# A change to a kernel

A Trainium2 kernel in raw Bass. Each change is traced through the code before it is run; then its result is given, and at the end why.

## The inputs

From the reference program:

~~~python
D_MODEL = 1024
BATCH = 1
SEQ = 512
DEPTH = 1
CHUNK = 64
MEM_LEN = 256
EPS = 1e-6
NEG = -1e30
FOX_HEAD_DIM = 64
D_FOX = 3 * D_MODEL // 4
FOX_HEADS = D_FOX // FOX_HEAD_DIM
Q_BLOCK = 128
D_S5 = 3 * D_MODEL // 4
S5_GROUP = 16
S5_GROUPS = D_S5 // S5_GROUP
S5_STATE = 64
D_MEM = D_MODEL // 2
MEM_HEADS = 4
MEM_HEAD_DIM = D_MEM // MEM_HEADS
N_BRANCH = 3
IN_SIZES = (D_FOX, D_FOX, D_FOX, FOX_HEADS, D_FOX,
            D_S5, D_S5,
            D_MEM, D_MEM,
            N_BRANCH * D_MODEL)
N_IN = sum(IN_SIZES)
DEPTH_2 = 2
HEAD_DIM = 64
A_Q_HEADS = 8
A_KV_HEADS = 2
B_GROUPS = ((128, 1), (512, 4), (2048, 16))
B_HEADS = 4
N_B = len(B_GROUPS)
D_FF = 4 * D_MODEL
GRID_W = 64
ROPE_THETA = 10000.0
A_Q_W = A_Q_HEADS * HEAD_DIM
A_KV_W = A_KV_HEADS * HEAD_DIM
B_W = B_HEADS * HEAD_DIM
IN_SIZES_2 = [A_Q_W, A_KV_W, A_KV_W] + [B_W] * (3 * N_B) + [D_MODEL, D_MODEL]
IN_W = sum(IN_SIZES_2)
IN_SPLITS = [int(v) for v in np.cumsum(IN_SIZES_2)[:-1]]
def setup_inputs(seed=0):
    out = dict(first_inputs(seed))
    for name, value in second_inputs(seed + 1).items():
        if name != "x":
            out[name + "_2"] = value
    return out
def setup_inputs(seed=0):
    import zlib
    import numpy as np
    out = dict(_drawn_inputs(seed))
    spreads = {}
    factors = {'g_norm': 8.0,
     'g_mem_norm': 8.0,
     'g_final': 2.84,
     'b_merge': 8.0,
     'lam_re': 64.0,
     'lam_im': 64.0,
     'log_step': 64.0,
     's5_b_re': 64.0,
     's5_b_im': 64.0,
     's5_c_re': 64.0,
     's5_c_im': 64.0,
     'b_glu': 8.0,
     'g_mix_2': 5.105,
     'q_norm_a_2': 8.0,
     'k_norm_a_2': 8.0,
     'q_norm_b_2': 8.0,
     'k_norm_b_2': 8.0}
    for name, (base, spread) in spreads.items():
        noise = np.random.default_rng([zlib.crc32(name.encode()), seed]).standard_normal(out[name].shape)
        drawn = base * np.exp(spread * noise) if base else spread * noise
        out[name] = __import__('jax').numpy.asarray(drawn.astype(out[name].dtype))
    for name, factor in factors.items():
        out[name] = (out[name] * factor).astype(out[name].dtype)
    return out
~~~

## The kernel

This version passes the check below. Parts that the changes do not touch are left out, as marked.

~~~python
import math
import numpy as np
import concourse.bass as bass
from concourse import mybir
F32 = mybir.dt.float32
F32R = mybir.dt.float32r
I32 = mybir.dt.int32
ALU = mybir.AluOpType
ACT = mybir.ActivationFunctionType
AX_X = mybir.AxisListType.X
P = 128
SEQ = 512
TT = SEQ // P
D = 1024
KD = D // P
EPS = 1e-6
NEG = -1e30
SLOTS = 3
HALVES = 4
SLAB_W = 256
# ... lines 21 to 26 left out
MEM, MEM_H, MEM_D = 256, 4, 128
# ... lines 28 to 30 left out
A_H, HD, B_H = 8, 64, 4
# ... lines 32 to 42 left out
    def __init__(self, sem):
        self.sem = sem
        self.total = 0
class Stage:
    def __init__(self, K, entry, tensor_entry):
        self.K = K
        self.entry = {e: entry for e in K.seen}
        if tensor_entry is not None:
            self.entry["tensor"] = tensor_entry
# ... lines 52 to 57 left out
        def _(e):
            for sem, value in self.entry[name].values():
                if self.K.seen[name].get(sem.name, 0) < value:
                    self.K.seen[name][sem.name] = value
                    e.wait_ge(sem, value)
            f(e)
# ... lines 64 to 71 left out
class Kit:
    def __init__(self, nc):
# ... lines 74 to 76 left out
        self.done = {}
        self.half_done = {}
        self.half_of = {}
        self.last = {}
        self.seen = {e: {} for e in ("sync", "tensor", "vector", "scalar")}
        self.rms_count = 0
        self.pool_turns = {}
        self.landings = {}
    def sig(self, name):
        if name not in self.signals:
            self.signals[name] = Signal(self.nc.alloc_semaphore(name))
        return self.signals[name]
    def link(self, engine, name, ins):
        s = self.sig(name)
        s.total += 1
        ins.then_inc(s.sem, 1)
        engine.wait_ge(s.sem, s.total)
    def stage(self, entry=None, tensor_entry=None):
        return Stage(self, dict(self.last if entry is None else entry), tensor_entry)
    def close(self, **last):
        for engine, signal in last.items():
            self.last[engine] = (signal.sem, signal.total)
# ... lines 99 to 101 left out
    def half(self, i, c):
# ... lines 103 to 109 left out
        while i in self.ada_slab:
            i += 1
        return i
    def slab_here(self, engine, i):
# ... lines 114 to 120 stand in the diff
        else:
            engine.wait_ge(self.sig("half_split").sem, self.half_of[key[0]] + min(key[1] + 1, 2))
    def weight_used(self, key, sem, value):
        if key[1] is None:
            self.done[key[0]] = (sem, value)
        else:
            for c in (0, 1) if key[1] == 2 else (key[1],):
                self.half_done[self.half_of[key[0]] + c] = (sem, value)
def load_weights(K, sp):
    for i, (src, _, _, _) in enumerate(K.slabs):
        if i >= SLOTS:
            j = i - SLOTS
            if K.slabs[j][3]:
                sp.wait_ge(K.sig("half_split").sem, K.half_of[j] + K.slabs[j][2] // P)
            else:
                sp.wait_ge(*K.done[j])
        landed = K.sig(f"slab_landed{i % SLOTS}").sem
        if len(src) == 1:
            sp.dma_start(K.slot(i), src[0]).then_inc(landed, 16)
        else:
            for s, part in enumerate(src):
                sp.dma_start(K.slot(i)[s * HD:(s + 1) * HD], part).then_inc(landed, 16)
def split_weights(K, pool):
    nc = K.nc
    hi_done, lo_done = K.sig("half_high"), K.sig("half_split")
# ... lines 146 to 156 stand in the diff
                pool.wait_ge(*K.half_done[j - HALVES])
            nc.gpsimd.tensor_scalar(hi, raw, 1.0, 1.0, ALU.mult, ALU.mult).then_inc(hi_done.sem, 1)
            pool.wait_ge(hi_done.sem, j + 1)
            nc.gpsimd.tensor_tensor(lo, raw, hi.bitcast(F32), ALU.subtract).then_inc(lo_done.sem, 1)
def plan_slabs(K, T):
    halves = 0
    landed = [0] * SLOTS
    K.first = {}
    def add(name, w, rows, col0, cols, split=True, part=None, pairs=False):
        nonlocal halves
        for c in range(0, cols, SLAB_W):
# ... lines 168 to 171 left out
            if pairs:
                half = (rows[1] - rows[0]) // 2
# ... lines 174 to 184 left out
    K.ada_after = {}
    K.ada_slab = {}
    n_ada = [0, 0]
    def ada(l):
# ... lines 189 to 192 left out
        last = len(K.slabs) - 1
        key = (last, 1) if K.slabs[last][3] else (last, None)
        K.ada_after[key] = len(K.slabs)
        K.ada_slab[len(K.slabs)] = (l, i)
        K.done[len(K.slabs)] = (K.sig("ada_scaled").sem, l * 24 + i + 1)
# ... lines 198 to 203 left out
    dm = (0, D)
# ... lines 205 to 219 left out
    for mp in range(4):
# ... lines 221 to 224 left out
    add_ada("out", T["w_out"][0], dm, 0, D, 0)
    for l in range(LAYERS):
        w2 = T["w_in_2"][l]
# ... lines 228 to 235 stand in the diff
            for c in range(4):
                if what == 1:
                    add(f"ff1{l}{kg}{c}", T["w_ff1_2"][l], dm, 0, FF, part=4 * kg + c)
# ... lines 239 to 250 left out
        ins = K.nc.scalar.activation(w[:, k, :], w[:, k, :], ACT.Copy, scale=K.c_act[:, k:k + 1])
# ... lines 252 to 267 left out
        ins = K.nc.tensor.matmul(K.ps[:, 7, 2 * (n % 2) + c:2 * (n % 2) + c + 1], K.ada_acc[:, n % 2, c * P:(c + 1) * P],
                                 K.ones[:, 0:1], start=True, stop=True)
# ... lines 270 to 276 left out
def tiles_stage(K, tiles, banks, act=None, dve=None, act_on=None, after=None, entry=None, arriving=None, tensor_entry=None):
    nc, ps = K.nc, K.ps
    made, taken, between = (K.sig(s) for s in ("tile_made", "tile_taken", "act_to_dve"))
    m0, t0, b0 = made.total, taken.total, between.total
    after = after or {}
    N = len(tiles)
# ... lines 283 to 289 left out
    for key, n in final.items():
        if key in K.ada_after:
# ... lines 292 to 295 left out
    both = act is not None and dve is not None
    on = [n for n in range(N) if act_on is None or act_on(n)]
    acted = lambda n: sum(1 for x in on if x <= n)
    def view(n):
        b = (n % bufs) * banks
        return ps[:, b:b + banks, :]
    with K.stage(entry, arriving[2] if arriving else tensor_entry) as block:
# ... lines 303 to 329 left out
            def _(e):
                for n in range(N):
                    for s in ada.get(n, []):
                        ada_scale(K, e, s)
        if act is not None:
            @block.scalar
            def _(e):
                j = 0
                for n in range(N):
                    if not both or n in on:
                        e.wait_ge(made.sem, m0 + n + 1)
                        if both and j >= 4:
                            e.wait_ge(taken.sem, t0 + on[j - 4] + 1)
                        act(e, n, view(n)).then_inc((between if both else taken).sem, 1)
# ... lines 344 to 346 left out
        if dve is not None:
            @block.vector
            def _(e):
                for n in range(N):
                    e.wait_ge(made.sem, m0 + n + 1)
                    if both:
                        e.wait_ge(between.sem, b0 + acted(n))
                    dve(e, n, view(n)).then_inc(taken.sem, 1)
# ... lines 355 to 362 left out
    if both:
        between.total += len(on)
        K.close(scalar=between)
    n_ada = sum(len(x) for x in ada.values())
    K.sig("ada_taken").total += n_ada
# ... lines 368 to 373 stand in the diff
    out = []
    for m in range(n_tiles):
        s = slab0
        for _ in range(m // 2):
            s = K.next_slab(s)
        c = (m % 2) * P
        if K.slabs[s][3]:
            hi, lo = K.half(s, m % 2)
            rh, rl = rhs
            pairs = [p for k in range(kt) for p in ((hi[:, k, :], rh[:, k, 0:n]), (hi[:, k, :], rl[:, k, 0:n]),
# ... lines 384 to 389 left out
def token_tiles(K, slab, x):
# ... lines 391 to 393 left out
    for t in range(TT):
        pairs = [p for k in range(KD) for p in ((xh[:, k, t * P:(t + 1) * P], hi[:, k, :]),
# ... lines 396 to 402 left out
    K.link(e, "dve_step", K.nc.vector.tensor_tensor(sq, x, x, ALU.mult))
    return K.nc.vector.tensor_tensor(K.sums, K.sums, sq, ALU.add)
def rms_stage(K, src, n, gain, dst, shift=None, summed=False):
# ... lines 406 to 432 left out
        def _(pe):
            for k in range(KS):
                if not summed:
                    pe.wait_ge(ready.sem, r0 + k + 1)
                nc.tensor.matmul(K.ps[:, 0, 0:n], K.ones, K.sums[:, 0:n] if summed else sq[:, k % 2, 0:n],
                                 start=(k == 0), stop=(k == KS - 1)).then_inc(used.sem, 1)
# ... lines 439 to 465 left out
    K.close(tensor=used)
    before = dict(K.last)
    K.close(scalar=root, vector=scaled)
    if pair:
        high.total += KD
# ... lines 471 to 477 stand in the diff
    S, M, X, I, Q, T, C, V, N = (K.sig(s) for s in names)
    s0, mm0, x0, i0, q0, t0, c0, v0, n0 = (g.total for g in (S, M, X, I, Q, T, C, V, N))
    U = len(steps)
# ... lines 481 to 499 stand in the diff
        w = steps[i]["width"]
        for u in range(2):
            x = probs[i % P_BUFS][:, u, 0:w]
            nc.gpsimd.tensor_scalar(x, x, K.rowrec[:, i % 4, u:u + 1], 1.0, ALU.mult, ALU.mult).then_inc(Q.sem, 1)
# ... lines 504 to 509 stand in the diff
                    w = st["width"]
                    if i >= S_BUFS:
                        pe.wait_ge(X.sem, x0 + 2 * (i - S_BUFS + 1))
                    for c, n in st["chunks"]:
                        for u in range(2):
                            lhsT, rhs = st["scores"](u, c, n)
                            ins = nc.tensor.matmul(s_view(i, u, w)[:, c:c + n], lhsT, rhs, start=True,
                                                   stop=st["diagonal"] is None or c + n < w)
                    if st["diagonal"] is not None:
                        for u in range(2):
# ... lines 520 to 541 stand in the diff
                    for u, b in order if st["apart"] else sorted(order):
                        ins = nc.tensor.matmul(st["place"](o_view(j), u), st["values"](u, b),
# ... lines 544 to 568 stand in the diff
                if i < U:
                    st = steps[i]
                    w = st["width"]
                    e.wait_ge(S.sem, s0 + i + 1)
# ... lines 573 to 575 left out
                    if st["bias"] is not None:
                        for u in range(2):
                            x = nc.vector.tensor_tensor_reduce(
                                out=s_view(i, u, w), in0=s_view(i, u, w), in1=st["bias"](u), scale=1.0, scalar=-3e38,
                                op0=ALU.add, op1=ALU.max, accum_out=K.rowmax[:, i % 4, u:u + 1])
# ... lines 581 to 587 stand in the diff
                    e.wait_ge(X.sem, x0 + 2 * (j + 1))
                    nc.vector.reciprocal(K.rowrec[:, j % 4, :], K.rowsum[:, j % 4, :]).then_inc(I.sem, 1)
                j = i - LAG - 2
                if 0 <= j < U:
# ... lines 592 to 603 stand in the diff
def exact_exp(K, e, out, x, t, n, p):
    v = K.nc.vector
    step = lambda ins: K.link(e, "dve_step", ins)
# ... lines 607 to 623 left out
    for part in (PI_1, PI_2, PI_3):
        step(v.scalar_tensor_tensor(x, t, -part, x, ALU.mult, ALU.add))
    step(v.tensor_scalar(x, x, -PI_TOP, PI_TOP, ALU.max, ALU.min))
def s5_stages(K, T):
    nc, R = K.nc, K.region
# ... lines 629 to 654 left out
    X = R("X", [P, G3, NC5], base + 8192)
# ... lines 656 to 660 left out
    w2 = w + 9216 + 2 * 8192 + 15360
    U = R("U", [P, G3, NC5], w2)
# ... lines 663 to 685 left out
    before = dict(K.last)
    loaded, ready, turned, acted = (K.sig(s) for s in ("s5_loaded", "s5_ready", "s5_turned", "s5_acted"))
# ... lines 688 to 691 left out
    l0, r0, t0, a0 = loaded.total, ready.total, turned.total, acted.total
# ... lines 693 to 777 left out
        def _(e):
            e.dma_start(K.scratch_x.rearrange("(t p) n -> p t n", p=P), K.xT[:, :, :]).then_inc(K.sig("x_away").sem, 16)
        @block.tensor
        def _(pe):
            pe.wait_ge(ready.sem, r0 + 2)
    tiles_stage(K, column_tiles(K, K.first["u"], 6, KD, K.hT), 1, act=u_act, entry=before)
    ut = K.sig("tile_taken")
    with K.stage(before) as block:
        @block.scalar
        def _(e):
            e.wait_ge(ut.sem, ut.total)
            e.dma_start(su.rearrange("(t p) n -> p t n", p=P), uP[:, :, :]).then_inc(K.sig("u_stored").sem, 16)
            e.wait_ge(ready.sem, r0 + 3)
            nc.scalar.activation(tB[:, :, :], tE[:, :, :], ACT.Sin).then_inc(acted.sem, 1)
            nc.scalar.activation(tC[:, :, :], tA[:, :, :], ACT.Sin).then_inc(acted.sem, 1)
# ... lines 793 to 797 left out
    K.close(vector=ready, tensor=turned, scalar=acted, loads=K.sig("u_stored"))
    for third in range(G5 // G3):
        s5_third(K, third, dict(pow_re=pow_re, pow_im=pow_im, angle8=angle8, mag8=mag8, C1=C1, C2=C2, bb1=bb1,
                                bb2=bb2, W=W, Bk=Bk, BkT=BkT, TT5=TT5, pad=pad, U=U, X=X, cosj=cosj, sinj=sinj,
                                rho=rho, t1=t1))
    K.close(loads=K.sig("y_stored"))
# ... lines 804 to 806 left out
        ga = K.sig("y_gelu")
        y0, g0 = yl.total, gd.total
        @block.vector
        def _(e):
            e.wait_ge(yl.sem, y0 + 32)
            for t in range(6):
                v.scalar_tensor_tensor(yP[:, t, :], uP[:, t, :], K.s5_d[:, t:t + 1], yP[:, t, :], ALU.mult,
                                       ALU.add).then_inc(gd.sem, 1)
        @block.scalar
        def _(e):
            e.dma_start(yP[:, :, :], sy.rearrange("(t p) n -> p t n", p=P)).then_inc(yl.sem, 16)
            e.dma_start(uP[:, :, :], su.rearrange("(t p) n -> p t n", p=P)).then_inc(yl.sem, 16)
            for t in range(6):
                e.wait_ge(gd.sem, g0 + t + 1)
                nc.scalar.activation(yP[:, t, :], yP[:, t, :], ACT.Gelu_apprx_tanh).then_inc(ga.sem, 1)
# ... lines 822 to 824 left out
    K.close(vector=gd, scalar=ga)
    tiles = []
# ... lines 827 to 833 left out
        K.link(e, "dve_step", v.scalar_tensor_tensor(th, th, 1.0, yP[:, n, :], ALU.add, ALU.mult))
# ... lines 835 to 837 left out
    tiles_stage(K, tiles, 1, act=glu_act, dve=glu_dve)
# ... lines 839 to 843 left out
    U, X, cosj, sinj, rho, t1 = (t[k] for k in ("U", "X", "cosj", "sinj", "rho", "t1"))
    a, b = third * G3, (third + 1) * G3
    ps = K.ps
    ld, dv, pe_, ac, tp = (K.sig(s) for s in ("third_loaded", "third_dve", "third_pe", "third_act", "toeplitz_laid"))
    l0, d0, p0, a0, tp0 = ld.total, dv.total, pe_.total, ac.total, tp.total
# ... lines 849 to 990 left out
    K.close(vector=gg, tensor=pe_, scalar=ac)
# ... lines 992 to 994 left out
    nc, R = K.nc, K.region
# ... lines 996 to 1001 left out
    at = {}
    r = 0
    for name, n in vec:
        at[name] = r
# ... lines 1006 to 1009 left out
        def _(sp):
            sp.dma_start(K.const[:, :], T["const_main"]).then_inc(ld.sem, 16)
            sp.dma_start(xn[:, :, :], T["x"][0].rearrange("(t p) d -> p t d", p=P)).then_inc(ld.sem, 16)
            for name, n in vec:
                a = T[name]
                a = a.rearrange("l (r n) -> (l r) n", n=P) if len(a.shape) == 2 else a.rearrange("(r n) -> r n", n=P)
                sp.dma_start(rows[at[name]:at[name] + n, 0, :], a).then_inc(ld.sem, 16)
            sp.dma_start(rows[0:96, 1, :], T["b_ada_2"].rearrange("l (r n) -> (l r) n", n=P)).then_inc(ld.sem, 16)
            sp.dma_start(K.b_forget[:, :], T["b_forget"].rearrange("l h -> h l")).then_inc(ld.sem, 16)
        @block.vector
        def _(e):
            v.memset(K.eps[:, :], EPS).then_inc(K.sig("eps_set").sem, 1)
    ld.total += 16 * (4 + len(vec))
    K.sig("eps_set").total += 1
    K.close(loads=ld, vector=K.sig("eps_set"))
    tiles = [[(0, P, 0, rows[0:n_rows, 0, :], None, None, True, True),
              (0, P, P, rows[0:96, 1, :], None, None, True, True)]]
    tiles += turn_tiles(lambda n, b: xn[:, b, n * P:(n + 1) * P], KD, TT)
    def take(e, n, ps):
        if n == 0:
            v.tensor_copy(K.cols[:, 0, 0:n_rows], ps[:, 0, 0:n_rows])
            return v.tensor_copy(K.cols[:, 1, 0:96], ps[:, 0, P:P + 96])
        return v.tensor_copy(K.xT[:, n - 1, :], ps[:, 0, :])
    tiles_stage(K, tiles, 1, dve=take)
    col = lambda name, n, off=0: K.cols[:, 0, at[name] + off:at[name] + off + n]
    K.g_norm, K.g_mem_norm, K.g_final = col("g_norm", 8), col("g_mem_norm", 8), col("g_final", 8)
    K.s5_d = col("s5_d", 6)
    K.g_mix = [col("g_mix_2", 8, 8 * l) for l in range(LAYERS)]
    K.g_mlp = [col("g_mlp_2", 8, 8 * l) for l in range(LAYERS)]
    K.c_col = col("c_2", 8)
    K.b_ada = [K.cols[:, 1, 48 * l:48 * l + 48] for l in range(LAYERS)]
# ... lines 1041 to 1043 left out
        def _(e):
            v.tensor_scalar(K.half_b_glu[:, :], col("b_glu", 6), 0.5, None, ALU.mult)
            v.tensor_scalar(K.half_b_merge[:, :], col("b_merge", 24), 0.5, None, ALU.mult).then_inc(ha.sem, 1)
        @block.scalar
        def _(e):
            nc.scalar.activation(K.c_act[:, :], K.c_col, ACT.Silu).then_inc(si.sem, 1)
    ha.total += 1
    si.total += 1
    K.close(vector=ha, scalar=si)
def fox_stages(K, T, away):
    nc, R = K.nc, K.region
# ... lines 1055 to 1060 left out
    causal = R("causal", [P, P], 95744)
    causal_half = R("causal_half", [P, P], 96256, mybir.dt.bfloat16)
    ident_half = R("ident_half", [P, P], 96512, mybir.dt.bfloat16)
    K.ident_half = ident_half[:, :]
    hT = K.hT
    s = K.first["f"]
    tiles = [[m[:5] + ((s, 2),) + m[6:] for m in t] for t in column_tiles(K, s, 1, KD, hT)]
    def f_act(e, n, ps):
        return nc.scalar.activation(fw[:, 0, :], ps[0:FOX_H, 0, :], ACT.Identity, bias=K.b_forget[:, 0:1])
    tiles_stage(K, tiles, 1, act=f_act)
    before = dict(K.last)
    K.sig("x_back").total += 16
    K.close(store=away, x_back=K.sig("x_back"))
# ... lines 1074 to 1076 left out
        def _(e):
            step = lambda i: K.link(e, "dve_step", i)
            step(v.tensor_scalar(fw[:, 1, :], fw[:, 0, :], 0.0, None, ALU.min))
            e.wait_ge(ln.sem, 1)
            step(v.tensor_tensor(fw[:, 1, :], fw[:, 1, :], fw[:, 2, :], ALU.subtract))
            step(v.memset(fw[:, 3, :], 1.0))
            step(v.tensor_tensor_scan(fw[:, 0, :], fw[:, 3, :], fw[:, 1, :], 0.0, ALU.mult, ALU.add))
            v.tensor_scalar(fw[:, 4, :], fw[:, 0, :], -1.0, None, ALU.mult).then_inc(sm.sem, 1)
        @block.scalar
        def _(e):
            step = lambda i: K.link(e, "act_step", i)
            step(nc.scalar.activation(fw[:, 2, :], fw[:, 0, :], ACT.Abs))
            step(nc.scalar.activation(fw[:, 2, :], fw[:, 2, :], ACT.Exp, scale=-1.0))
            nc.scalar.activation(fw[:, 2, :], fw[:, 2, :], ACT.Ln, bias=K.one[0:FOX_H, 0:1]).then_inc(ln.sem, 1)
            e.wait_ge(sm.sem, 1)
            e.dma_start(K.scratch_f, fw[:, 4, :]).then_inc(fr.sem, 16)
            e.dma_start(causal[:, :], T["const_causal"]).then_inc(fr.sem, 16)
            e.wait_ge(fr.sem, 32)
            rows = K.scratch_f.rearrange("(o h) n -> o (h n)", o=1).broadcast_to([P, FOX_H * SEQ])
            e.dma_start(forget[:, :, :].rearrange("p h n -> p (h n)"), rows).then_inc(fr.sem, 16)
# ... lines 1097 to 1099 left out
    K.close(vector=sm, scalar=ln)
    tiles = column_tiles(K, K.first["q"], 6, KD, hT) + column_tiles(K, K.first["k"], 6, KD, hT)
# ... lines 1102 to 1105 left out
    tiles_stage(K, tiles, 1, act=qk_act, tensor_entry=before)
    K.close(loads=K.sig("forget_rows"))
    tiles = []
# ... lines 1109 to 1113 left out
    tiles_stage(K, tiles, 1, dve=v_dve)
# ... lines 1115 to 1117 left out
        def _(e):
            v.tensor_copy(causal_half[:, :], causal[:, :])
            v.tensor_copy(ident_half[:, :], K.ident).then_inc(halves.sem, 1)
    halves.total += 1
    K.close(halves=halves)
    probs = R("fox_probs", [P, 3, 2, SEQ], 61440)
    turned = R("fox_turned", [P, 2, 2, SEQ], 87552)
    steps = []
# ... lines 1126 to 1146 left out
        t0, t1 = tmp[:, n % 4, 0, :], tmp[:, n % 4, 1, :]
        K.link(e, "dve_step", v.scalar_tensor_tensor(t1, t0, 1.0, ps[:, 0, :], ALU.add, ALU.mult))
        return v.scalar_tensor_tensor(y[:, n, :], y[:, n, :], 0.5, t1, ALU.mult, ALU.mult)
    tiles_stage(K, column_tiles(K, K.first[slab], n_tiles, KD, K.hT), 1, act=act, dve=dve)
def mem_stages(K, T):
    nc, R = K.nc, K.region
# ... lines 1153 to 1157 left out
    tiles = column_tiles(K, K.first["mk"], 4, KD, memT, n=MEM)
# ... lines 1159 to 1172 left out
    tiles_stage(K, tiles, 1, dve=dve)
    probs = R("mem_probs", [P, 3, 2, MEM], 40960)
    turned = R("mem_turned", [P, 2, 2, MEM], 49152)
    steps = []
# ... lines 1177 to 1189 left out
    tiles = []
    for mp in range(n_pairs):
        for b, (src, kt) in enumerate(branches):
# ... lines 1193 to 1201 left out
        mp, b, j = n // (2 * nb), n // 2 % nb, n % 2
# ... lines 1203 to 1209 left out
        t0, t1 = tmp[:, n % 4, 0, :], tmp[:, n % 4, 1, :]
        if b == 0:
            return v.scalar_tensor_tensor(merged[:, m, :], t0, 1.0, ps[:, 1, :], ALU.add, ALU.mult)
        K.link(e, "dve_step", v.scalar_tensor_tensor(t1, t0, 1.0, ps[:, 1, :], ALU.add, ALU.mult))
# ... lines 1214 to 1217 left out
        K.link(e, "dve_step", v.tensor_copy(parts[0][:, m, :], merged[:, m, :]))
        return v.tensor_tensor(parts[1][:, m, :], merged[:, m, :], parts[0][:, m, :].bitcast(F32), ALU.subtract)
    tiles_stage(K, merge_tiles(K, branches, 4, names), 2, act=act, dve=dve)
def block_one(K, T):
    nc, R = K.nc, K.region
    v = nc.vector
    K.y_s5 = R("y_s5", [P, 6, SEQ], 87552)
    K.y_fox = R("y_fox", [P, 6, SEQ], 75264)
# ... lines 1226 to 1231 left out
        def _(e):
            e.dma_start(away, K.y_s5[:, :, :]).then_inc(sv.sem, 16)
            e.dma_start(K.xT[:, :, :], K.scratch_x.rearrange("(t p) n -> p t n", p=P)).then_inc(K.sig("x_back").sem, 16)
# ... lines 1235 to 1240 left out
        def _(e):
            e.dma_start(memn[:, :, :], T["mem"][0].rearrange("(t p) d -> p t d", p=P)).then_inc(ml.sem, 16)
            e.dma_start(K.y_s5[:, :, :], away).then_inc(sr.sem, 16)
# ... lines 1244 to 1271 left out
def qkv_stage(K, l, rope, gn, arriving):
# ... lines 1273 to 1285 left out
    with K.stage() as block:
        @block.vector
        def _(e):
            e.wait_ge(rl.sem, r0 + 16 * 9)
            for i in range(8):
# ... lines 1291 to 1295 left out
                for lo in range(0, HD, 2 * half):
                    for x, y in ((lo, lo + half), (lo + half, lo)):
                        gs = gn[:, i, y:y + half].unsqueeze(1).broadcast_to([P, TT, half])
                        ins = v.scalar_tensor_tensor(TS[:, i, :, x:x + half], rope[:, a + 1, :, x:x + half], sc, gs,
# ... lines 1300 to 1307 left out
    MA, SQ, SU, RO, SC, DO, VT = (K.sig(s) for s in names)
# ... lines 1309 to 1315 left out
    with K.stage(before, arriving[2]) as block:
# ... lines 1317 to 1353 left out
        def _(e):
            for q, i in enumerate(qk_i):
# ... lines 1356 to 1364 left out
                if i == 2:
                    e.wait_ge(VT.sem, b["qkv_v_taken"] + 1)
# ... lines 1367 to 1371 left out
                x.then_inc(SC.sem, 1)
                e.wait_ge(SC.sem, b["qkv_scaled"] + q + 1)
                ix = QK[i]
                half = 16 if ix < 2 else 32
# ... lines 1376 to 1386 left out
                v.tensor_tensor(out, tv, B, ALU.add).then_inc(DO.sem, 1)
    MA.total += 12
    for s in (SQ, SU, RO, SC, DO):
        s.total += len(qk_i)
# ... lines 1391 to 1396 stand in the diff
    gains = K.gains
    ada = K.ada[:, l, :]
    ga, rl = K.sig("gains_ready"), K.sig("rope_loaded")
    rope = R(f"rope{l}", [P, 4, TT, HD], 0)
    gn = R(f"gn{l}", [P, 8, HD], 20480)
    with K.stage() as block:
        @block.vector
        def _(e):
            for i, (at, g) in enumerate(((8, K.g_mix[l]), (32, K.g_mlp[l]))):
                v.scalar_tensor_tensor(gains[:, i, :], ada[:, at:at + 8], 1.0, g, ALU.add, ALU.mult)
            v.tensor_scalar(gains[:, 2, :], ada[:, 16:24], 0.5, None, ALU.mult).then_inc(ga.sem, 1)
        @block.scalar
        def _(e):
            e.dma_start(rope[:, :, :, :], T["const_rope"].rearrange("p (a t d) -> p a t d", a=4, t=TT)
                        ).then_inc(rl.sem, 16)
            src = [T["q_norm_a_2"][l:l + 1, :], T["k_norm_a_2"][l:l + 1, :]]
            for gi in range(3):
                src += [T["q_norm_b_2"][l, gi:gi + 1, :], T["k_norm_b_2"][l, gi:gi + 1, :]]
            for i, a in enumerate(src):
                e.dma_start(gn[:, i, :], a.broadcast_to([P, HD])).then_inc(rl.sem, 16)
# ... lines 1417 to 1448 stand in the diff
    for j in range(4):
        for i in range(TT):
            def scores(u, c, n, j=j, i=i):
                rows = slice(u * HD, (u + 1) * HD)
                return aq[rows, j, i * P:(i + 1) * P], ak[rows, 0, c:c + n]
            def values(u, b):
# ... lines 1455 to 1462 stand in the diff
    turned = [R(f"turned_b{k}{l}", [P, 2, 768], at) for k, at in enumerate((0, 76800))]
    steps = []
    for h in range(B_H // 2):
        for i in range(TT):
# ... lines 1467 to 1473 left out
            def values(u, b, h=h, i=i):
                g, t = (0, b) if b < TT else (b - TT + 1, i)
                return bv[:, g, t, (2 * h + u) * HD:(2 * h + u + 1) * HD]
# ... lines 1477 to 1488 stand in the diff
    square = R(f"squared{l}", [P, 2, SEQ], 81920)
# ... lines 1490 to 1496 left out
    tiles, place, after, ended, made = [], [], {}, {}, 0
# ... lines 1498 to 1524 left out
def turn_back_stage(K):
    v = K.nc.vector
    K.xo = K.region("xo", [P, TT, D], 0)
    tiles = []
# ... lines 1529 to 1538 left out
        def _(sp):
            for j in range(TT):
                sp.dma_start(out[0].rearrange("(i j) d -> i j d", j=4)[:, j, :], K.xo[:, j, :]).then_inc(st.sem, 16)
            sp.wait_ge(st.sem, 16 * TT)
# ... lines 1543 to 1585 left out
        def _(sp):
            load_weights(K, sp)
        @block.gpsimd
        def _(pool):
            split_weights(K, pool)
        store_stage(K, out)
def constants():
# ... lines 1593 to 1597 left out
    causal = np.where(p[None, :] <= p[:, None], 0.0, NEG).astype(np.float32)
    main = np.concatenate([np.eye(P), np.ones((P, P)), swap, counts], 1).astype(np.float32)
# ... lines 1600 to 1609 left out
    rope = np.stack([a.reshape(P, 4, HD) for a in tabs], 1).reshape(P, -1).astype(np.float32)
    mask = np.zeros((P, TT, 768), np.float32)
    for i in range(TT):
        q = (4 * p + i)[:, None]
        k0 = (4 * np.arange(P)[None, :] + np.arange(4)[:, None]).reshape(1, -1)
        own = (4 * p + i)[None, :]
# ... lines 1616 to 1622 stand in the diff
        "k_norm_a_2", "q_norm_b_2", "k_norm_b_2", "w_branch_a_2", "w_branch_b_2", "w_out_2", "w_ff1_2", "w_ff2_2"]
def kernel(**inputs):
# ... lines 1625 to 1630 left out
    for name, value in data.items():
        a = np.ascontiguousarray(value)
        arrays[f"in_{name}_dram"] = a
        T[name] = nc.dram_tensor(f"in_{name}_dram", a.shape, mybir.dt.from_np(a.dtype), kind="ExternalInput").ap()
# ... lines 1635 to 1638 left out
~~~

## The check

Each version is built for the chip and then run in the instruction-level simulator with its race detector on. The run must end, and the outputs must be finite and agree with the reference within bounds. A version can fail by a data race, a semaphore race, a deadlock, NaN or inf, wrong values, a read of memory that it has not written, or a refusal by the build. The simulator fills memory that was never written with NaN and refuses most reads of bytes that still belong to an earlier tile. The race detector takes semaphore waits and drains, with what follows from them, as order. Queue order serves between TensorE's matmuls and transposes, except in the row-tile case below; on another engine it does not order a compute instruction's write after an earlier compute instruction's read, whatever the distance. It also counts as data races, when nothing orders them, two engines on one PSUM bank and 32-partition quadrant, reads included; two matmuls from different row tiles of one tiling mode into one bank and quadrant; and two Pool instructions in which different Q7 cores both read or both write the same 16 partitions, the cores being counted from each operand's start partition. A wait on an engine's compute instruction covers its earlier compute instructions. Most reads of SBUF or PSUM bytes last written under another tensor's name are refused, padding included.

## Change 1, to the kernel above

~~~diff
--- before.py
+++ after.py
@@ -114,7 +114,9 @@
         engine.wait_ge(self.sig(f"slab_landed{i % SLOTS}").sem, 16 * self.landings[i])
     def third_split(self, i):
         split = [j for j in range(i, len(self.slabs)) if self.slabs[j][3]]
-        return split[2]
+        return self.half_of[split[2]]
+    def turn_before(self, half, f):
+        self.pool_turns.setdefault(half, []).append(f)
     def weight_here(self, engine, key):
         if key[1] is None:
             self.slab_here(engine, key[0])
@@ -146,11 +148,12 @@
     for i, (_, _, w, split) in enumerate(K.slabs):
         if not split:
             continue
-        for turn in K.pool_turns.get(i, ()):
-            turn(pool)
-        K.slab_here(pool, i)
         for c in range(w // P):
             j = K.half_of[i] + c
+            for turn in K.pool_turns.get(j, ()):
+                turn(pool)
+            if c == 0:
+                K.slab_here(pool, i)
             raw = K.slot(i)[:, :, c * P:(c + 1) * P]
             hi, lo = K.half(i, c)
             if j >= HALVES:
@@ -228,8 +231,9 @@
         add(f"qkv{l}", w2, dm, 0, 3072)
         for mp in range(4):
             add(f"m{l}{mp}ga", w2, dm, 3072, D, part=mp)
+            add(f"m{l}{mp}gb", w2, dm, 4096, D, part=mp)
+        for mp in range(4):
             add(f"m{l}{mp}pa", T["w_branch_a_2"][l], (0, 512), 0, D, False, part=mp, pairs=True)
-            add(f"m{l}{mp}gb", w2, dm, 4096, D, part=mp)
             add(f"m{l}{mp}pb", T["w_branch_b_2"][l], (0, 256), 0, D, False, part=mp)
         add(f"out{l}", T["w_out_2"][l], dm, 0, D)
         for what, kg in FF_ORDER:
@@ -368,6 +372,41 @@
     K.close(tensor=made, vector=taken)
     if n_ada:
         K.close(ada=K.sig("ada_taken"))
+class Stream:
+    def __init__(self, K, tiles, banks, take):
+        self.K, self.tiles, self.banks, self.take_one = K, tiles, banks, take
+        self.made, self.taken = K.sig("stream_made"), K.sig("stream_taken")
+        self.m0, self.t0 = self.made.total, self.taken.total
+        self.fed = self.took = 0
+        self.seen = set()
+        self.size = len(tiles[0])
+        for n, t in enumerate(tiles):
+            for m in t:
+                K.weight_used(m[5], self.made.sem, self.m0 + n + 1)
+        self.made.total += len(tiles)
+        self.taken.total += len(tiles)
+    def feed(self, pe, upto):
+        K = self.K
+        while self.fed < upto:
+            n, j = divmod(self.fed, self.size)
+            _, _, _, lhsT, rhs, key, start, stop = self.tiles[n][j]
+            if j == 0:
+                before = [m for m in range(n) if self.banks[m] == self.banks[n]]
+                if before:
+                    pe.wait_ge(self.taken.sem, self.t0 + before[-1] + 1)
+            if key not in self.seen:
+                self.seen.add(key)
+                K.weight_here(pe, key)
+            ins = K.nc.tensor.matmul(K.ps[:, self.banks[n], :], lhsT, rhs, start=start, stop=stop)
+            if stop:
+                ins.then_inc(self.made.sem, 1)
+            self.fed += 1
+    def take(self, e, upto):
+        while (self.took + 1) * self.size <= upto:
+            n = self.took
+            e.wait_ge(self.made.sem, self.m0 + n + 1)
+            self.take_one(e, n, self.K.ps[:, self.banks[n], :]).then_inc(self.taken.sem, 1)
+            self.took += 1
 def products(bank, rows, cols, pairs, key):
     return [(bank, rows, cols, a, b, key, i == 0, i == len(pairs) - 1) for i, (a, b) in enumerate(pairs)]
 def column_tiles(K, slab0, n_tiles, kt, rhs, n=SEQ, bank=0):
@@ -471,7 +510,7 @@
         low.total += KD
         K.close(scalar=high, vector=low)
     return low, l0, before
-def attention_stage(K, steps, probs, turned, first_slab):
+def attention_stage(K, steps, probs, turned, first_slab, stream=None, paces=None):
     nc, ps = K.nc, K.ps
     names = ("scores_made", "max_made", "exp_made", "sum_inverted", "probs_made", "probs_turned", "turned_copied",
              "values_made", "values_copied")
@@ -481,19 +520,31 @@
     wide = max(st["width"] for st in steps) > 512
     S_BUFS, O_BUFS = (1, 1) if wide else (2, 2)
     P_BUFS, T_BUFS, LAG = len(probs), len(turned), 2
+    if stream is not None:
+        S_BUFS, O_BUFS = 1, 1
+    GROUPS = 3 if stream is not None and wide else 1
     def s_view(i, u, w):
+        if stream is not None:
+            if not wide:
+                return ps[:, u, 0:w]
         if wide:
             return ps[:, 2 * u:2 * u + 2, :].rearrange("p b n -> p (b n)")[:, 0:w]
         return ps[:, 2 * (i % 2) + u, 0:w]
     def t_view(u, w):
+        if stream is not None:
+            return ps[:, 2 + u, 0:w]
         if wide:
             return ps[:, 4:7, :].rearrange("p b n -> p (b n)")[:, u * w:(u + 1) * w]
         return ps[:, 4 + u, 0:w]
     def t_pair(w):
+        if stream is not None:
+            return ps[:, 2:4, 0:w]
         if wide:
             return ps[:, 4:7, :].rearrange("p b n -> p (b n)").rearrange("p (u n) -> p u n", u=2)
         return ps[:, 4:6, 0:w]
     def o_view(i):
+        if stream is not None:
+            return ps[:, 6 if wide else 4, :]
         return ps[:, 7, :] if wide else ps[:, 6 + i % 2, :]
     def normalised(pool, i):
         pool.wait_ge(I.sem, i0 + i + 1)
@@ -504,6 +555,8 @@
     with K.stage() as block:
         @block.tensor
         def _(pe):
+            if stream is not None:
+                pe.wait_ge(stream.taken.sem, stream.t0 + paces[0] // stream.size)
             for i in range(U + LAG + 1):
                 if i < U:
                     st = steps[i]
@@ -520,22 +573,37 @@
                             ins = nc.tensor.matmul(s_view(i, u, w)[:, w - P:w], K.ident_half, st["diagonal"],
                                                    start=False, stop=True)
                     ins.then_inc(S.sem, 1)
+                if stream is not None:
+                    stream.feed(pe, paces[i + 1] if GROUPS == 1 else (paces[i] + paces[i + 1]) // 2)
                 j = i - LAG
                 if 0 <= j < U:
                     w = steps[j]["width"]
                     pe.wait_ge(Q.sem, q0 + 2 * (j + 1))
-                    if j >= 1:
-                        pe.wait_ge(C.sem, c0 + j)
-                    for u in range(2):
-                        for b in range(w // P):
-                            ins = nc.tensor.transpose(t_view(u, w)[:, b * P:(b + 1) * P],
-                                                      probs[j % P_BUFS][:, u, b * P:(b + 1) * P], K.ident)
-                    ins.then_inc(T.sem, 1)
+                    if GROUPS == 1:
+                        if j >= 1:
+                            pe.wait_ge(C.sem, c0 + j)
+                        for u in range(2):
+                            for b in range(w // P):
+                                ins = nc.tensor.transpose(t_view(u, w)[:, b * P:(b + 1) * P],
+                                                          probs[j % P_BUFS][:, u, b * P:(b + 1) * P], K.ident)
+                        ins.then_inc(T.sem, 1)
+                    else:
+                        for k in range(GROUPS):
+                            g = GROUPS * j + k
+                            if k == 2:
+                                stream.feed(pe, paces[i + 1])
+                            if g >= 2:
+                                pe.wait_ge(C.sem, c0 + g - 1)
+                            for x in range(4):
+                                u, b = divmod(4 * k + x, w // P)
+                                ins = nc.tensor.transpose(ps[:, 4 + g % 2, x * P:(x + 1) * P],
+                                                          probs[j % P_BUFS][:, u, b * P:(b + 1) * P], K.ident)
+                            ins.then_inc(T.sem, 1)
                 j = i - LAG - 1
                 if 0 <= j < U:
                     st = steps[j]
                     nb = st["width"] // P
-                    pe.wait_ge(C.sem, c0 + j + 1)
+                    pe.wait_ge(C.sem, c0 + GROUPS * (j + 1))
                     if j >= O_BUFS:
                         pe.wait_ge(N.sem, n0 + j - O_BUFS + 1)
                     order = [(u, b) for b in range(nb) for u in range(2)]
@@ -544,25 +612,39 @@
                                                turned[j % T_BUFS][:, u, b * P:(b + 1) * P],
                                                start=(b == 0), stop=(b == nb - 1))
                     ins.then_inc(V.sem, 1)
+            if stream is not None:
+                stream.feed(pe, paces[-1])
         @block.scalar
         def _(e):
-            for i in range(U + LAG):
+            for i in range(U + LAG + 1):
                 if i < U:
                     w = steps[i]["width"]
                     e.wait_ge(M.sem, mm0 + i + 1)
                     if i >= P_BUFS:
-                        e.wait_ge(T.sem, t0 + i - P_BUFS + 1)
+                        e.wait_ge(T.sem, t0 + GROUPS * (i - P_BUFS + 1))
                     for u in range(2):
                         nc.scalar.activation(probs[i % P_BUFS][:, u, 0:w], s_view(i, u, w), ACT.Exp,
                                              bias=K.negmax[:, i % 4, u:u + 1],
                                              accum_out=K.rowsum[:, i % 4, u:u + 1]).then_inc(X.sem, 1)
+                if stream is not None:
+                    stream.take(e, paces[i + 1] if GROUPS == 1 else (paces[i] + paces[i + 1]) // 2)
                 j = i - LAG
                 if 0 <= j < U:
                     w = steps[j]["width"]
-                    e.wait_ge(T.sem, t0 + j + 1)
                     if j >= T_BUFS:
                         e.wait_ge(V.sem, v0 + j - T_BUFS + 1)
-                    nc.scalar.activation(turned[j % T_BUFS][:, :, 0:w], t_pair(w), ACT.Copy).then_inc(C.sem, 1)
+                    if GROUPS == 1:
+                        e.wait_ge(T.sem, t0 + j + 1)
+                        nc.scalar.activation(turned[j % T_BUFS][:, :, 0:w], t_pair(w), ACT.Copy).then_inc(C.sem, 1)
+                    else:
+                        flat = turned[j % T_BUFS].rearrange("p u n -> p (u n)")
+                        for k in range(GROUPS):
+                            g = GROUPS * j + k
+                            e.wait_ge(T.sem, t0 + g + 1)
+                            nc.scalar.activation(flat[:, 512 * k:512 * k + 512], ps[:, 4 + g % 2, :], ACT.Copy
+                                                 ).then_inc(C.sem, 1)
+                if stream is not None and i == U + LAG:
+                    stream.take(e, paces[-1])
         @block.vector
         def _(e):
             for i in range(U + LAG + 2):
@@ -581,7 +663,7 @@
                         K.link(e, "dve_step", x)
                         nc.vector.tensor_scalar(nm, K.rowmax[:, i % 4, :], -1.0, None, ALU.mult).then_inc(M.sem, 1)
                     else:
-                        b = 2 * (i % 2)
+                        b = 2 * (i % 2) if stream is None else 0
                         nc.vector.tensor_reduce(nm, ps[:, b:b + 2, 0:w], AX_X, ALU.max, negate=True).then_inc(M.sem, 1)
                 j = i - 1
                 if 0 <= j < U:
@@ -592,12 +674,19 @@
                     st = steps[j]
                     e.wait_ge(V.sem, v0 + j + 1)
                     nc.vector.tensor_copy(st["out"], st["whole"](o_view(j))).then_inc(N.sem, 1)
-    def turn(pool):
+    if stream is None:
+        def turn(pool):
+            for i in range(U):
+                normalised(pool, i)
+        K.turn_before(K.third_split(first_slab), turn)
+    else:
+        half, n = K.half_of[first_slab], len(stream.tiles)
         for i in range(U):
-            normalised(pool, i)
-    K.pool_turns.setdefault(K.third_split(first_slab), []).append(turn)
-    for g in (S, M, I, T, C, V, N):
+            K.turn_before(half + min(paces[i] // stream.size + 3, n), lambda pool, i=i: normalised(pool, i))
+    for g in (S, M, I, V, N):
         g.total += U
+    for g in (T, C):
+        g.total += GROUPS * U
     for g in (X, Q):
         g.total += 2 * U
     K.close(tensor=V, scalar=C, vector=N)
@@ -1391,6 +1480,48 @@
     VT.total += 4
     K.tok, K.pairs, K.av, K.bv = tok, pairs, av, bv
     K.close(tensor=MA, scalar=VT, vector=DO)
+def turn_stage(K, turn, stream, paces):
+    nc, ps = K.nc, K.ps
+    made, acted, taken = (K.sig(s) for s in ("turn_made", "turn_acted", "turn_taken"))
+    m0, a0, t0 = made.total, acted.total, taken.total
+    SC, DO, VT = (K.sig(s) for s in ("qkv_scaled", "qkv_done", "qkv_v_taken"))
+    done = DO.total - 9
+    BUFS, ACTED = 5, 5
+    with K.stage(tensor_entry={}) as block:
+        @block.tensor
+        def _(pe):
+            pe.wait_ge(VT.sem, VT.total)
+            pe.wait_ge(SC.sem, SC.total)
+            stream.feed(pe, paces[0])
+            for n, (src, _, after) in enumerate(turn):
+                pe.wait_ge(DO.sem, done + after)
+                if n >= BUFS:
+                    if n - BUFS < ACTED:
+                        pe.wait_ge(acted.sem, a0 + n - BUFS + 1)
+                    else:
+                        pe.wait_ge(taken.sem, t0 + n - BUFS - ACTED + 1)
+                for b, x in enumerate(src):
+                    ins = nc.tensor.transpose(ps[:, n % BUFS, b * P:(b + 1) * P], x, K.ident)
+                ins.then_inc(made.sem, 1)
+                stream.feed(pe, paces[n + 1])
+        @block.scalar
+        def _(e):
+            e.wait_ge(K.sig("x_spilled").sem, K.sig("x_spilled").total)
+            stream.take(e, paces[0])
+            for n in range(len(turn)):
+                if n < ACTED:
+                    e.wait_ge(made.sem, m0 + n + 1)
+                    nc.scalar.activation(turn[n][1], ps[:, n % BUFS, :], ACT.Copy).then_inc(acted.sem, 1)
+                stream.take(e, paces[n + 1])
+        @block.vector
+        def _(e):
+            for n in range(ACTED, len(turn)):
+                e.wait_ge(made.sem, m0 + n + 1)
+                nc.vector.tensor_copy(turn[n][1], ps[:, n % BUFS, :]).then_inc(taken.sem, 1)
+    made.total += len(turn)
+    acted.total += ACTED
+    taken.total += len(turn) - ACTED
+    K.close(tensor=made, scalar=acted, vector=taken)
 def layer(K, T, l):
     nc, R = K.nc, K.region
     v = nc.vector
@@ -1417,32 +1548,49 @@
     ga.total += 1
     K.close(vector=ga)
     arriving = rms_stage(K, K.xT, SEQ, gains[:, 0, :], K.hT, shift=ada[:, 0:8], summed=l > 0)
+    sx, xs = K.scratch_x.rearrange("(t p) n -> p t n", p=P), K.sig("x_spilled")
+    with K.stage() as block:
+        @block.scalar
+        def _(e):
+            e.dma_start(sx, K.xT[:, :, :]).then_inc(xs.sem, 16)
+    xs.total += 16
     qkv_stage(K, l, rope, gn, arriving)
     tok, pairs, av, bv = K.tok, K.pairs, K.av, K.bv
     aq = R(f"aq{l}", [P, 4, SEQ], 0)
     ak = R(f"ak{l}", [P, 1, SEQ], 8192)
     bq = R(f"bq{l}", [P, 3, 2, SEQ], 10240)
     bk = R(f"bk{l}", [P, 3, 2, SEQ], 87040)
+    gates = [K.xT[:, n, :] for n in range(8)]
+    gates += [R(f"gates{at}{l}", [P, SEQ], at)[:, :] for at in (55296, 57344, 59392, 61440, 6144, 8192, 34816, 36864)]
+    gate_of = lambda m, b: gates[4 * (m // 2) + 2 * b + m % 2]
+    gate_slab = K.first[f"m{l}0ga"]
+    tiles = []
+    for mp in range(4):
+        for b in "ab":
+            tiles += column_tiles(K, K.first[f"m{l}{mp}g{b}"], 2, KD, K.hT)
+    stream = Stream(K, tiles, [(6, 5, 7)[(n + 1) % 3] if n < 10 else 7 for n in range(16)],
+                    lambda e, n, ps: nc.scalar.activation(gates[n], ps, ACT.Tanh, scale=0.5))
     turn = []
     for pr in range(4):
-        turn.append(([pairs[:, t, pr].rearrange("p s d -> p (s d)") for t in range(TT)], aq[:, pr, :]))
-    turn.append(([tok[:, 2, t, 0:P] for t in range(TT)], ak[:, 0, :]))
+        turn.append(([pairs[:, t, pr].rearrange("p s d -> p (s d)") for t in range(TT)], aq[:, pr, :], 2))
+    turn.append(([tok[:, 2, t, 0:P] for t in range(TT)], ak[:, 0, :], 3))
     for j in range(6):
         for pr in range(2):
             turn.append(([tok[:, 3 + j, t, pr * P:(pr + 1) * P] for t in range(TT)],
-                         (bq, bk)[j % 2][:, j // 2, pr, :]))
-    tiles = [[(0, P, b * P, a, None, None, True, True) for b, a in enumerate(src)] for src, _ in turn]
-    tiles_stage(K, tiles, 1, dve=lambda e, n, ps: v.tensor_copy(turn[n][1], ps[:, 0, :]))
+                         (bq, bk)[j % 2][:, j // 2, pr, :], 4 + j))
+    turn_pace = [24 + 3 * n for n in range(15)] + [68, 70, 72]
+    turn_stage(K, turn, stream, turn_pace)
     probs = R(f"probs_a{l}", [P, 4, 2, SEQ], 22528)
     turned = R(f"turned_a{l}", [P, 2, 2, SEQ], 76800)
     ya = R(f"ya{l}", [P, 4, SEQ], 40960)
     yb = R(f"yb{l}", [P, 2, SEQ], 82944)
-    mask = R(f"mask{l}", [P, TT, 768], 49152)
+    mask = R(f"mask{l}", [P, TT, 768], 49152, mybir.dt.bfloat16)
     ml = K.sig("mask_loaded")
     with K.stage() as block:
         @block.scalar
         def _(e):
-            e.dma_start(mask[:, :, :], T["const_mask"].rearrange("p (t n) -> p t n", t=TT)).then_inc(ml.sem, 16)
+            e.dma_start(mask[:, :, :], T["const_mask"].bitcast(mybir.dt.bfloat16).rearrange("p (t n) -> p t n", t=TT)
+                        ).then_inc(ml.sem, 16)
     place = lambda o, u: o[u * HD:(u + 1) * HD, 0:P]
     whole = lambda o: o[:, 0:P]
     steps = []
@@ -1455,8 +1603,8 @@
                 return av[:, b, u * HD:(u + 1) * HD]
             steps.append(dict(width=SEQ, chunks=[(0, 256), (256, 256)], scores=scores, bias=None, diagonal=None,
                               values=values, place=place, whole=whole, apart=True, out=ya[:, j, i * P:(i + 1) * P]))
-    merge_slab = K.first[f"m{l}0ga"]
-    attention_stage(K, steps, [probs[:, k] for k in range(4)], [turned[:, k] for k in range(2)], merge_slab)
+    attention_stage(K, steps, [probs[:, k] for k in range(4)], [turned[:, k] for k in range(2)], gate_slab, stream,
+                    [72 + 9 * i for i in range(19)] + [240, 252])
     ml.total += 16
     K.close(loads=ml)
     probs = R(f"probs_b{l}", [P, 3, 2, 768], 22528)
@@ -1477,12 +1625,33 @@
             steps.append(dict(width=768, chunks=[(0, 256), (256, 256), (SEQ, P), (SEQ + P, P)], scores=scores,
                               bias=bias, diagonal=None, values=values, place=place, whole=whole, apart=True,
                               out=yb[:, h, i * P:(i + 1) * P]))
-    attention_stage(K, steps, [probs[:, k] for k in range(3)], [t[:, :, :] for t in turned], merge_slab)
-    mixed = R(f"mixed{l}", [P, KD, SEQ], 0)
-    split = (R(f"mixed_high{l}", [P, KD, SEQ], 49152, F32R), R(f"mixed_low{l}", [P, KD, SEQ], 65536, F32R))
-    merge_stage(K, [(ya, 4), (yb, 2)],
-                lambda mp, b: (K.first[f"m{l}{mp}g{'ab'[b]}"], K.first[f"m{l}{mp}p{'ab'[b]}"]), None, mixed,
-                R(f"mix_tmp{l}", [P, 4, 2, SEQ], 16384), split)
+    attention_stage(K, steps, [probs[:, k] for k in range(3)], [t[:, :, :] for t in turned], gate_slab, stream,
+                    [252 + 12 * i for i in range(12)] + [384])
+    K.close(stream=stream.taken)
+    mixed = R(f"mixed{l}", [P, 2, 2, SEQ], 26624)
+    split = (R(f"mixed_high{l}", [P, KD, SEQ], 10240, F32R), R(f"mixed_low{l}", [P, KD, SEQ], 65536, F32R))
+    def mix_dve(e, m, ps):
+        x, y = mixed[:, m % 2, 0, :], mixed[:, m % 2, 1, :]
+        v.scalar_tensor_tensor(x, gate_of(m, 0), 1.0, ps[:, 0, :], ALU.add, ALU.mult)
+        K.link(e, "dve_step", v.scalar_tensor_tensor(y, gate_of(m, 1), 1.0, ps[:, 1, :], ALU.add, ALU.mult))
+        K.link(e, "dve_step", v.tensor_tensor(x, x, y, ALU.add))
+        K.link(e, "dve_step", v.tensor_copy(split[0][:, m, :], x))
+        return v.tensor_tensor(split[1][:, m, :], x, split[0][:, m, :].bitcast(F32), ALU.subtract)
+    tiles = []
+    for mp in range(4):
+        pa = column_tiles(K, K.first[f"m{l}{mp}pa"], 2, 4, ya)
+        pb = column_tiles(K, K.first[f"m{l}{mp}pb"], 2, 2, yb, bank=1)
+        tiles += [pa[j] + pb[j] for j in range(2)]
+    before, xb, mt = dict(K.last), K.sig("x_back"), K.sig("tile_taken")
+    gated_4 = mt.total + 4
+    tiles_stage(K, tiles, 2, dve=mix_dve)
+    with K.stage(before) as block:
+        @block.scalar
+        def _(e):
+            e.wait_ge(mt.sem, gated_4)
+            e.dma_start(K.xT[:, :, :], sx).then_inc(xb.sem, 16)
+    xb.total += 16
+    K.close(x_back=xb)
     def residual(m, ps, gate):
         return v.scalar_tensor_tensor(K.xT[:, m, :], ps[:, 0, :], gate[:, m:m + 1], K.xT[:, m, :], ALU.mult, ALU.add)
     K.sums = R(f"squares_summed{l}", [P, SEQ], 97664)[:, :]
@@ -1616,7 +1785,8 @@
         mask[:, i, 0:SEQ] = np.where(np.abs(q - k0) <= 64, 0.0, NEG)
         mask[:, i, SEQ:SEQ + P] = np.where(np.abs(q - own) <= 256, 0.0, NEG)
         mask[:, i, SEQ + P:] = np.where((q - own) % 16 == 0, 0.0, NEG)
-    return {"const_main": main, "const_causal": causal, "const_rope": rope, "const_mask": mask.reshape(P, -1)}
+    mask = (mask.reshape(P, -1).view(np.uint32) >> 16).astype(np.uint16)
+    return {"const_main": main, "const_causal": causal, "const_rope": rope, "const_mask": mask}
 _INS = ["x", "mem", "g_norm", "g_mem_norm", "g_final", "w_in", "b_forget", "b_merge", "w_mem_kv", "lam_re", "lam_im",
         "log_step", "s5_b_re", "s5_b_im", "s5_c_re", "s5_c_im", "s5_d", "w_glu", "b_glu", "w_proj_fox", "w_proj_s5",
         "w_proj_mem", "w_out", "c_2", "w_ada_2", "b_ada_2", "g_mix_2", "g_mlp_2", "w_in_2", "q_norm_a_2",
~~~

### Trace

1. The hunks in order.
 - `third_split` returns a half index; `turn_before` is added.
 - `split_weights` runs turns per half, before `slab_here`.
 - Slab order: eight gate slabs, then pa/pb.
 - New `Stream`.
 - `attention_stage` gets `stream`, `paces`, new bank views, `GROUPS`, one more ACT trip, and per-half Pool turns.
 - New `turn_stage`.
 - In `layer`: xT is spilled to `scratch_x`, gates go to xT and eight regions, the mask becomes bf16, and a new mix stage reloads xT.
 - `constants` packs the mask to uint16.

2. Old users of the Pool turns: `third_split` now gives `self.half_of[split[2]]`, and `split_weights` looks up `j = K.half_of[i] + c`. The turn still runs before that slab's landing wait, because `if c == 0: K.slab_here` follows the turns. Unchanged for fox and memory.

3. Stream size. A gate tile has 8 k-steps of three products, 24 matmuls, so 16 tiles make 384. Banks by `(6, 5, 7)[(n + 1) % 3]`: n=0→5, 1→7, 2→6, 3→5, 7→7, 8→6, 9→5, then 7 from n=10. The tuple unpacking matches `products`.

4. Do the pace lists run short? Turn has 17 entries and 18 paces. Attention A has U=16, trips 0..18, and reads up to `paces[19]`=240; the list has 21 entries. Attention B has U = 2·4 = 8, trips 0..10, and reads `paces[11]`=384; the list has 13. All indices exist.

5. Banks in the turn stage: transposes use 0..4, stream tiles 0..2 use 5, 7, 6. The tensor queue has `tensor_entry={}`, so are the qkv PSUM readers finished? It waits `VT.total` and `SC.total`, the value copies and the scalings, and the scale follows the squares. Part of qkv is left out, but the printed `SC` increment precedes rotation in SBUF. Bank reuse: n=5 waits acted 1, n=9 waits acted 5, n=10 waits taken 1 (tile 5, vector), n=16 waits taken 7 (tile 11). Each is the tile that held the bank. `DO.total - 9` with 2, 3, 4+j covers the token tiles, given `len(qk_i)` = 9 (three for A, six for B); its order is not printed.

6. ACT in the turn stage enters on all of `K.last`, so vector DO is complete before ACT writes `aq` over the rope bytes. It also waits `x_spilled` before tanh writes into xT, which orders the spill's read before the overwrite. The spill itself waits on the rms results and, in layer 1, on layer 0's `x_back`, which is closed into `K.last`.

7. Attention A banks: scores 0 and 1, transposes 2 and 3, values 4, stream 5..7. The K=64 row tiles at u=0 and u=1 stay in separate banks. With one score buffer, scores i wait `x0 + 2 * i`, both exponentials of i-1, and each waits on the max before it. With one value buffer, trip i needs N for i-4, which vector gives in trip i after S(i), issued earlier in that trip. No cycle there.

8. Attention B banks: scores 0..3, transposes 4 and 5, values 6, stream 7. Banks 5 and 6 held tiles 9 and 8; `paces[0] // stream.size` = 252//24 = 10, so ten tiles are taken first. Tile 10, half fed at 252, remains in bank 7, which nobody else touches, so its accumulation bits survive.

9. Grouped transposes: flat block 4k+x gives u, b by divmod 6, matching `flat[:, 512 * k:...]`. Group g waits C ≥ g-1, the copy of g-2 from the same bank. Values wait 3(j+1). Exp reuse waits T ≥ 3(i-2) with three buffers. T and C totals grow by `GROUPS * U`. These agree.

10. Can the single stream bank lock PE and ACT? B trip 1: PE issues scores 1, feeds to 270, and tile 11 waits for tile 10's take. ACT's trip 1 exp needs only S(1), already issued, then takes to 270, including tile 10. Trip 2: PE feeds to 282, then at k=2 to 288, starting no tile. Trip 3 feeds to 294 and starts tile 12; ACT takes tile 11 at the same pace. Trip 9 starts tile 15 at 360, and ACT's `take(366)` frees tile 14. The tail takes at `i == U + LAG`. No lock.

11. Pool placement. A turn i goes before half paces[i]//24+3: i=0 at 6, i=15 at 11; B i=0 at 13, i=6 and 7 at 16, the first `out` half. Reaching turn i needs at most tile paces[i]//24-2 finished, which PE passed by trip i+2 where Q(i) is needed. Conversely, the half fed in A trip i stands behind turns around i-8 or older. Half 16 runs its turns before `slab_here`, so the unsplit pa/pb slabs, not yet used, do not block them. No cycle.

12. Do gates overlap live data? Gates 8..11 occupy 55296..63488. The bf16 mask is 4·768·2 = 6144 bytes, ending at 55296. Gate 12 at 6144 begins where `turned_b0` ends (2·768·4). Gate 13 covers `ak`, dead in B. Gates 14 and 15 at 34816..38912 lie inside `probs_b` buffer 2 (22528+12288). Is it still live? That buffer serves steps 2 and 5 only; step 5's transposes are in PE trip 7, and tile 14 finishes in trip 8. ACT waits its `made`, which covers them. Where `av` and `bv` lie is left out; the 61440 gate cannot be checked against them.

13. Region names concatenate offset and layer: "gates61440" (6144, layer 0) against "gates614400" (61440, layer 0). No collision.

14. Mix stage. gate_of(m,b) = gates[4(m//2)+2b+m%2] matches the tile order mp, a/b, half. `K.close(stream=...)` makes vector wait all takes. `mixed` 26624..34816, `mixed_high` 10240..26624 and `mixed_low` 65536..81920 avoid gates, `ya` and `yb`. Writing x for m+2 after reads in m is covered by tile m+1's `dve_step` waits. xT reload waits `gated_4`: tiles 0..3, the only xT gates, are finished. `x_back` is closed before the residual.

15. Mask values: 0 stays 0, -1e30 truncates to about -9.97e29, still masking. The bias is the second SBUF input; scores are the only PSUM tensor input, as the Trainium skill's PSUM page requires of VectorE. A bf16 SBUF source beside fp32 is converted to the engine's fp32 arithmetic.

16. Weighing. No printed fault stands. The riskiest new access is gate 14 over `probs_b` buffer 2, closed by `e.wait_ge(self.made.sem, self.m0 + n + 1)` and the pace of tile 14. The open risk is the unseen place of `av` and `bv` against the 61440 gate. The forecast is a pass.

Verdict before the run: it passes the check (chance of passing: 79 in 100).

### Result

The version passed the check. It also gave the right result on a Trainium2 chip.

## Why change 1 passed

A near version failed with a data race:

~~~text
PsumBankConflict: PSUM bank conflict (core 0): PE WRITE(ps) and the earlier PE WRITE(ps) both use PSUM bank 1, partitions 0-31, and nothing orders them: the earlier instruction is PE instruction #4830 and engine PE is only synchronized with PE instructions through #4816. PSUM collision: two Tensor Engine matmuls from different row tiles (stationary operands at SBUF partitions 64 and 0, tiling mode 64x128) write the same PSUM bank quadrant (partitions 0-127 and 0-127) without ordering. The PE array runs different row tiles of one tiling mode concurrently; on trn2 this is NRT error 1004 (PSUM_COLLISION) at 4 or more fp32 columns per matmul and silently wrong sums at 1-2 columns.
[cut]
~~~

From that version to this one (the hunks that bear on the fault; 4 others are left out):

~~~diff
--- before.py
+++ after.py
@@ -523,8 +523,9 @@
     if stream is not None:
         S_BUFS, O_BUFS = 1, 1
-    flat = lambda b, n: ps[:, b:b + n, :].rearrange("p b n -> p (b n)")
+    GROUPS = 3 if stream is not None and wide else 1
     def s_view(i, u, w):
         if stream is not None:
-            return flat(0, 3)[:, u * w:(u + 1) * w] if wide else ps[:, u, 0:w]
+            if not wide:
+                return ps[:, u, 0:w]
         if wide:
             return ps[:, 2 * u:2 * u + 2, :].rearrange("p b n -> p (b n)")[:, 0:w]
@@ -574,21 +575,34 @@
                     ins.then_inc(S.sem, 1)
                 if stream is not None:
-                    stream.feed(pe, paces[i + 1])
+                    stream.feed(pe, paces[i + 1] if GROUPS == 1 else (paces[i] + paces[i + 1]) // 2)
                 j = i - LAG
                 if 0 <= j < U:
                     w = steps[j]["width"]
                     pe.wait_ge(Q.sem, q0 + 2 * (j + 1))
-                    if j >= 1:
-                        pe.wait_ge(C.sem, c0 + j)
-                    for u in range(2):
-                        for b in range(w // P):
-                            ins = nc.tensor.transpose(t_view(u, w)[:, b * P:(b + 1) * P],
-                                                      probs[j % P_BUFS][:, u, b * P:(b + 1) * P], K.ident)
-                    ins.then_inc(T.sem, 1)
+                    if GROUPS == 1:
+                        if j >= 1:
+                            pe.wait_ge(C.sem, c0 + j)
+                        for u in range(2):
+                            for b in range(w // P):
+                                ins = nc.tensor.transpose(t_view(u, w)[:, b * P:(b + 1) * P],
+                                                          probs[j % P_BUFS][:, u, b * P:(b + 1) * P], K.ident)
+                        ins.then_inc(T.sem, 1)
+                    else:
+                        for k in range(GROUPS):
+                            g = GROUPS * j + k
+                            if k == 2:
+                                stream.feed(pe, paces[i + 1])
+                            if g >= 2:
+                                pe.wait_ge(C.sem, c0 + g - 1)
+                            for x in range(4):
+                                u, b = divmod(4 * k + x, w // P)
+                                ins = nc.tensor.transpose(ps[:, 4 + g % 2, x * P:(x + 1) * P],
+                                                          probs[j % P_BUFS][:, u, b * P:(b + 1) * P], K.ident)
+                            ins.then_inc(T.sem, 1)
                 j = i - LAG - 1
                 if 0 <= j < U:
                     st = steps[j]
                     nb = st["width"] // P
-                    pe.wait_ge(C.sem, c0 + j + 1)
+                    pe.wait_ge(C.sem, c0 + GROUPS * (j + 1))
                     if j >= O_BUFS:
                         pe.wait_ge(N.sem, n0 + j - O_BUFS + 1)
@@ -614,12 +628,22 @@
                                              accum_out=K.rowsum[:, i % 4, u:u + 1]).then_inc(X.sem, 1)
                 if stream is not None:
-                    stream.take(e, paces[i + 1])
+                    stream.take(e, paces[i + 1] if GROUPS == 1 else (paces[i] + paces[i + 1]) // 2)
                 j = i - LAG
                 if 0 <= j < U:
                     w = steps[j]["width"]
-                    e.wait_ge(T.sem, t0 + j + 1)
                     if j >= T_BUFS:
                         e.wait_ge(V.sem, v0 + j - T_BUFS + 1)
-                    nc.scalar.activation(turned[j % T_BUFS][:, :, 0:w], t_pair(w), ACT.Copy).then_inc(C.sem, 1)
+                    if GROUPS == 1:
+                        e.wait_ge(T.sem, t0 + j + 1)
+                        nc.scalar.activation(turned[j % T_BUFS][:, :, 0:w], t_pair(w), ACT.Copy).then_inc(C.sem, 1)
+                    else:
+                        flat = turned[j % T_BUFS].rearrange("p u n -> p (u n)")
+                        for k in range(GROUPS):
+                            g = GROUPS * j + k
+                            e.wait_ge(T.sem, t0 + g + 1)
+                            nc.scalar.activation(flat[:, 512 * k:512 * k + 512], ps[:, 4 + g % 2, :], ACT.Copy
+                                                 ).then_inc(C.sem, 1)
+                if stream is not None and i == U + LAG:
+                    stream.take(e, paces[-1])
         @block.vector
         def _(e):
~~~

The easiest place to break was the wide step's scores. The stream needs banks, and two heads of 768 fp32 columns would just fit three 512-column banks. The near version packed them so: `flat(0, 3)[:, u * w:(u + 1) * w]` gives head 0 columns 0 to 767 and head 1 columns 768 to 1535, so both have columns in bank 1. The heads' 64-row stationary operands start at partitions 0 and 64, two row tiles of mode 64x128. Its message reports two PE writes to bank 1, from partitions 64 and 0. Likely they are head 1's first chunk (768 to 1023) and head 0's third (512 to 639).

The deciding rule, in the message, the check's text and the Trainium skill's PSUM page, is that different row tiles of one tiling mode may not write one bank and quadrant unordered; queue order does not serve.

Here the wide case falls through to `ps[:, 2 * u:2 * u + 2, :]`: banks 0 and 1 for head 0, 2 and 3 for head 1. That costs a fourth bank, so transposes go in three groups through banks 4 and 5, each after the first two held by `pe.wait_ge(C.sem, c0 + g - 1)`, leaving 6 for values and 7 for the stream.

The trace in hindsight. The forecast was right, the real risk only half closed. Step 7 checks row tiles for A; step 8 gives B's "scores 0..3" without saying which head owns which bank, the point that failed nearby.

Step 11, "turns around i-8 or older", is false: half 7 is first fed in trip 10 and stands behind turn 5, and half 6 in trip 8 behind turn 2, so i-5 or i-6; still no cycle. Its B list leaves out i=5, whose pace of 312 also gives half 16. Step 15, "about -9.97e29", is false: -1e30 cut to bf16 is about -9.95e29, which still masks. Its "second SBUF input" is wrong too: the bias is the second input and the only tensor input in SBUF.

The left-out place of `av` and `bv` (steps 12 and 16) and the unprinted `DO` order (step 5) were open; the pass settles both for this run.

To carry over. When a change repacks matmul outputs into fewer PSUM banks, list for each bank the start partitions of the stationary operands that write it, with their tiling modes; two row tiles of one tiling mode must not share a bank and quadrant unordered.
